# A change to a kernel

A Trainium2 kernel in Tile. Each change is traced through the code before it is run; then its result is given, and at the end why.

## The inputs

From the reference program:

~~~python
D_MODEL = 1024
BATCH = 1
SEQ = 256
DEPTH = 1
D_MIX = D_MODEL
D_MLSTM = D_MIX // 2
D_DIFF = D_MIX - D_MLSTM
ML_HEADS = 4
ML_HD = D_MLSTM // ML_HEADS
CONV_W = 4
CHUNK = 128
DA_HEADS = 4
DA_VD = D_DIFF // DA_HEADS
DA_QD = DA_VD // 2
Q_BLOCK = 128
REL_BUCKETS = 32
REL_MAX_DIST = 128
N_GROUPS = 4
EXP_PER_GROUP = 8
N_EXPERTS = N_GROUPS * EXP_PER_GROUP
TOP_K_FINE = 2
D_FF_EXP = 512
EPS = 1e-6
SUBLN_EPS = 1e-5
IN_COLS = 3 * D_MLSTM + 3 * D_DIFF
DEPTH_2 = 2
PLE_DIM = 256
D_FF = 2816
ROPE_THETA = 10000.0
RET_THETA = 10000.0
N_NORMS = 7
A_HEADS = 4
A_DK = 128
A_DV = 128
A_CHUNK = 64
B_Q_HEADS = 8
B_KV_HEADS = 2
B_HEAD_DIM = 64
B_WINDOW = 128
B_BLOCK = 128
C_HEADS = 4
C_DK = 256
C_DV = 512
C_CHUNK = 128
N_EVEN = (DEPTH_2 + 1) // 2
N_ODD = DEPTH_2 // 2
A_KW = A_HEADS * A_DK
A_VW = A_HEADS * A_DV
B_QW = B_Q_HEADS * B_HEAD_DIM
B_KW = B_KV_HEADS * B_HEAD_DIM
EVEN_IN = 2 * A_KW + 2 * A_VW + B_QW + 2 * B_KW
EVEN_OUT = A_VW + B_QW
C_KW = C_HEADS * C_DK
def setup_inputs(seed=0):
    out = dict(first_inputs(seed))
    for name, value in second_inputs(seed + 1).items():
        if name != "x":
            out[name + "_2"] = value
    return out
def setup_inputs(seed=0):
    import zlib
    import numpy as np
    out = dict(_drawn_inputs(seed))
    spreads = {}
    factors = {'b_rg': 3.401,
     'b_re': 3.521,
     'hgrn_lb_2': 6.872,
     'conv_b': 5.058,
     'm_norm_g': 3.312,
     'm_skip': 12.664,
     'da_norm_g': 2.976,
     'norm2_g': 2.815}
    for name, (base, spread) in spreads.items():
        noise = np.random.default_rng([zlib.crc32(name.encode()), seed]).standard_normal(out[name].shape)
        drawn = base * np.exp(spread * noise) if base else spread * noise
        out[name] = __import__('jax').numpy.asarray(drawn.astype(out[name].dtype))
    for name, factor in factors.items():
        out[name] = (out[name] * factor).astype(out[name].dtype)
    return out
~~~

## The kernel

This version passes the check below. Parts that the changes do not touch are left out, as marked.

~~~python
import math
from contextlib import ExitStack, contextmanager
import numpy as np
import concourse.bass as bass
import concourse.tile as tile
from concourse import mybir
F32 = mybir.dt.float32
F32R = mybir.dt.float32r
I32 = mybir.dt.int32
U32 = mybir.dt.uint32
AF = mybir.ActivationFunctionType
OP = mybir.AluOpType
AX = mybir.AxisListType.X
PSUM = bass.MemoryType.PSUM
S, D = 256, 1024
NE, EPG, NG, SLOT = 32, 8, 4, 64
# ... lines 17 to 19 left out
RP = 2
# ... lines 21 to 24 left out
P_C0 = P_A + P_E * NE
def _const_tables():
# ... lines 27 to 41 left out
    put("iota64", np.tile(1 + np.arange(SLOT), (128, 1)))
    put("pmod", (1 + p % SLOT)[:, None])
# ... lines 44 to 89 left out
_ROW = [("bmg", 8), ("lqk", 256), ("br", 36), ("onorm", 128), ("sinks", 8), ("ronorm", 512), ("post", D)]
# ... lines 91 to 99 left out
def _layout(i):
# ... lines 101 to 117 left out
    gu = np.stack([eg.reshape(NE, 8, 128, 2, 256), eu.reshape(NE, 8, 128, 2, 256)], axis=4)
    ex = cat([gu.reshape(NE, 8, 128, PW), ed.reshape(NE, 4, 128, PW)], axis=1)
# ... lines 120 to 130 left out
    qb = qb.reshape(D, 8, 64)[:, perm].reshape(D, 512)
    kv = cat([kb, vb], axis=1)
    ob = weo[512:].reshape(8, 64, D)[perm].reshape(512, D)
# ... lines 134 to 150 left out
    W = c(W.reshape(n // RP, RP, 128, PW).transpose(0, 2, 1, 3).reshape(n // RP, 128, RP * PW))
    def col(v):
        return v.reshape(-1, 128).T
    prm = {
# ... lines 155 to 159 left out
        "wr": cat([i["w_re"][0].reshape(D, 32), i["w_rg"][0]], axis=1).reshape(8, 128, 36)
# ... lines 161 to 174 left out
    return {
        "w": W,
        "xt": c(i["x"][0].T.reshape(8, 128, S).transpose(1, 0, 2)),
        "prm": c(cat([prm[k] for k, _ in _PRM], axis=1)),
        "prm2": c(cat([prm2[k] for k, _ in _PRM2], axis=1)),
        "row": c(cat([row[k].reshape(-1) for k, _ in _ROW])[None]),
# ... lines 181 to 190 left out
class Turn:
    def __init__(self, K, gain, nxt, half=False, gate=None):
        self.K, self.g, self.nxt, self.f, self.gate = K, gain, nxt, 4.0 if half else 1.0, gate
        self.z = K.tw.tile([128, 8, S], F32, name="z")
        self.wait, self.adds = [], []
        self.acc = None
    def bank(self, c, y):
        K, nc = self.K, self.K.nc
        n = y.shape[1]
        cs = slice(c, c + n)
        z = self.z[:, cs, :]
        if self.gate is not None:
            nc.scalar.activation(z, y, AF.Sigmoid)
            nc.vector.tensor_tensor(z, z, self.gate[:, cs, :], op=OP.mult)
            self.later(lambda: self.squares(c, z), c + n == 8)
            if c + n == 8:
                for f in self.adds:
                    f()
        else:
            self.squares(c, y)
            self.later(lambda: [nc.scalar.activation(z[:, i, :], y[:, i, :], AF.Copy, scale=self.g[:, c + i:c + i + 1])
                                for i in range(n)], c + n == 8)
# ... lines 213 to 216 left out
    def squares(self, c, y):
        K, nc = self.K, self.K.nc
        n = y.shape[1]
        sq = K.tw.tile([128, S], F32, name="sq7")[:, None, :] if c == 7 else K.tw.tile([128, 2, S], F32, name="sq", bufs=2)[:, :n, :]
        nc.scalar.activation(sq, y, AF.Square)
        if c == 0:
            self.acc = K.tw.tile([128, S], F32, name="zacc")
            (nc.vector if self.gate is None else nc.gpsimd).tensor_tensor(self.acc, sq[:, 0, :], sq[:, 1, :], op=OP.add)
        elif c < 7:
            def add(eng):
                for i in range(n):
                    eng.tensor_tensor(self.acc, self.acc, sq[:, i, :], op=OP.add)
            if self.gate is None:
# ... lines 230 to 234 left out
        else:
            self.last = sq[:, 0, :]
    def finish(self):
        K, nc = self.K, self.K.nc
        K.warm(3 if self.gate is None else 12)
        r = K.cols([self.acc, self.last], self.f)
        if self.gate is not None:
# ... lines 242 to 248 left out
        R = K.spread(r)
        if self.gate is not None:
            K.ahead(4)
        K.warm(3)
        def step(c):
            z = self.z[:, c, :]
            nc.vector.tensor_tensor(z, z, R, op=OP.mult)
            if self.gate is None:
# ... lines 257 to 269 left out
class Kern:
# ... lines 271 to 273 left out
    CAP = SLOT
    def __init__(self, ctx, tc, A):
# ... lines 276 to 283 left out
        self.gp = ctx.enter_context(tc.tile_pool(name="glob", bufs=1))
        ctx.enter_context(tc.manual_schedule())
        self.X = Halves(self.gp)
        self.acc = self.gp.tile([128, S], F32, name="acc")
# ... lines 288 to 322 left out
    def slot(self, r):
        return r[0].tile([128, RP * PW], F32, name=r[2])
    def load(self, eng=None):
# ... lines 326 to 328 left out
        for q in range(len(self.rings) - 1 if i < P_C0 // RP else 0, -1, -1):
# ... lines 330 to 348 left out
    def raw(self):
        if not self.pieces:
            t, self.cur = self.ring.pop(0)
            self.pieces = [t[:, i * PW:(i + 1) * PW] for i in range(RP)]
# ... lines 353 to 387 left out
    def nap(n):
        for _ in range(n):
            yield
    def pump(self, n=None):
        for _ in range(min(n or self.PUMP, len(self.side))):
# ... lines 393 to 430 left out
    def run(self, gen):
        for _ in gen:
# ... lines 433 to 449 left out
    def xT_tiles(self):
        if self.xw is None:
            return [self.slot(self.rings[2]).rearrange("p (c s) -> p c s", c=8).bitcast(F32R) for _ in range(2)]
        return (self.xw.tile([128, 8, S], F32R, name="xh"), self.xw.tile([128, 8, S], F32R, name="xl"))
    def cols(self, accs, f=1.0, eps=1e-6, vr=None):
        nc = self.nc
        p = self.bank()
        for t in range(2):
            for i, a in enumerate(accs):
                self.mm(p[:, t:t + 1], a[:, t * 128:(t + 1) * 128], self.k["ones"][:, 0:1],
                        start=i == 0, stop=i == len(accs) - 1)
        v, r = vr or [self.tw.tile([128, 2], F32, name=n, bufs=2) for n in ("cv", "cr")]
        nc.vector.tensor_scalar(v, p[:, :2], f / D, f * eps, op0=OP.mult, op1=OP.add)
        nc.gpsimd.tensor_tensor(r, v, self.k["mhalf"][:, :2], op=OP.pow)
        return r
# ... lines 465 to 471 left out
    def prepare(self, gain, norm=True, step=None, more={}):
        nc, X = self.nc, self.X
        hi, lo = self.xT = self.xT_tiles()
        def low(c):
            if gain is None:
                nc.vector.tensor_tensor(lo[:, c, :], X[:, c, :], hi[:, c, :].bitcast(F32), op=OP.subtract)
            else:
                nc.vector.scalar_tensor_tensor(lo[:, c, :], X[:, c, :], gain[:, c:c + 1], hi[:, c, :].bitcast(F32),
                                               op0=OP.mult, op1=OP.subtract)
        def squares(c):
            if c == 0:
                nc.scalar.activation(self.acc, X[:, c, :], AF.Square)
# ... lines 484 to 486 left out
            nc.gpsimd.tensor_tensor(self.acc, self.acc, q, op=OP.add)
        for c in range(8):
# ... lines 489 to 493 left out
            if c:
                low(c - 1)
            if c in more and self.left:
                self.split(more[c])
        low(7)
        if 8 in more and self.left:
            self.split()
    def warm(self, n):
        p = self.bank()
        for _ in range(n):
            self.mm(p, self.zero[:, :128], self.zero, start=True, stop=True)
    def begin(self, side=4):
        b = [self.bank() for _ in range(2)]
        w = [self.take() for _ in range(4)]
# ... lines 508 to 511 left out
        for i0 in range(0, 4, side):
# ... lines 513 to 515 left out
            for c in range(8):
                if c == 7 and i0 + side == 4 and not self.norm:
                    self.r = self.cols([self.acc])
# ... lines 519 to 536 left out
    def reach(self):
        R = self.tw.tile([128, S], F32, name="R")
# ... lines 539 to 545 left out
    def out(self, n):
        b = [self.bank() for _ in range(n)]
# ... lines 548 to 568 left out
    def bank(self):
        return self.ps.tile([128, 512], F32, name="pb")
    def block1(self):
        nc, tc, A = self.nc, self.tc, self.A
        with ExitStack() as cx:
            self.xw = None
            self.tw = cx.enter_context(tc.tile_pool(name="twA", bufs=1))
# ... lines 576 to 578 left out
            dp = cx.enter_context(tc.tile_pool(name="dramA", bufs=1, space=bass.MemoryType.DRAM))
# ... lines 580 to 598 left out
            mqk = t4([128, D], "a")
# ... lines 600 to 627 left out
            bd = dp.tile([4, 128 * 384], F32, name="bd")
# ... lines 629 to 632 left out
            wk = cw.enter_context(tc.tile_pool(name="wkA", bufs=2, side="right"))
# ... lines 634 to 637 left out
            def conv(h, pc):
                acc = cact[:, h, :]
                w = pr["convw"][:, 4 * h:4 * h + 4]
                nc.vector.tensor_scalar(acc, pc[:, :S], w[:, 3:4], pr["convb"][:, h:h + 1], op0=OP.mult, op1=OP.add)
                for j in (2, 1, 0):
                    o = 3 - j
                    nc.vector.scalar_tensor_tensor(acc[:, o:], pc[:, :S - o], w[:, j:j + 1], acc[:, o:],
                                                   op0=OP.mult, op1=OP.add)
                return acc
# ... lines 647 to 727 left out
            def mheads(hs, v, mT, hn, mv):
                for h in hs:
# ... lines 730 to 741 left out
                    wt = wk.tile([128, 384], F32, name="wt")
                    yield
                    nc.vector.scalar_tensor_tensor(wt, p[:, :384], 128.0 ** -0.5, e, op0=OP.mult, op1=OP.mult)
                    yield
                    p = bank()
                    self.mm(p[:, 0:129], wt[:, :128], vtok[:, 0, h, :], start=True, stop=True)
                    self.mm(p[:, 256:385], wt[:, 128:256], vtok[:, 0, h, :], start=True, stop=False)
                    self.mm(p[:, 256:385], wt[:, 256:384], vtok[:, 1, h, :], start=False, stop=True)
# ... lines 750 to 862 left out
            pvm = [bank() for _ in range(2)]
# ... lines 864 to 876 left out
            zs = self.sq
# ... lines 878 to 901 left out
                ready.add(h)
                if h == 0:
                    self.side.append(heads((0, 2)))
                if h == 1:
                    self.side.append(heads((1, 3)))
            pvd = [bank() for _ in range(2)]
            self.run(self.tok(pvd, xT, 512))
            for t in range(2):
                nc.vector.tensor_scalar(vd[:, t, :], pvd[t], rc[:, t:t + 1], None, op0=OP.mult)
            ready.add("v")
            pz = []
            for hh in (0, 2):
                p = bank()
                for h in (hh, hh + 1):
                    self.feat(p[:, (h - hh) * S:(h - hh + 1) * S], xT)
                    self.pump()
                pz.append(p)
            self.rings[2][1] = 2
            self.fill()
            for i, p in enumerate(pz):
                o = zs[:, 2 * i:2 * i + 2, :]
                self.scaled(o, two(p), R)
                nc.scalar.activation(o, o, AF.Sigmoid)
            ready.add("z")
            po = self.out(4)
            self.X = Halves(self.gp)
            xr = []
            def reload(tag):
                t = t4([128, 4, S], tag)
                c = 4 * len(xr)
                nc.scalar.dma_start(t, A["xt"][:, c:c + 4, :])
                xr.append(t)
            def close(c, y):
                b = c // 2
                o = self.X[:, 2 * b:2 * b + 2, :]
                nc.vector.tensor_tensor(o, xr[b // 2][:, 2 * (b % 2):2 * (b % 2) + 2, :], y, op=OP.add)
                sq = self.sq[:, 2 * (b % 2):2 * (b % 2) + 2, :]
                nc.scalar.activation(sq, o, AF.Square)
                if b == 0:
                    nc.gpsimd.tensor_tensor(self.acc, sq[:, 0, :], sq[:, 1, :], op=OP.add)
                elif b < 3:
                    for i in range(2):
                        nc.gpsimd.tensor_tensor(self.acc, self.acc, sq[:, i, :], op=OP.add)
                else:
                    nc.vector.tensor_tensor(sq[:, 0, :], sq[:, 0, :], sq[:, 1, :], op=OP.add)
            for c in (4, 5, 6, 7, 0, 1):
                while c not in done:
                    self.pump()
                self.down(po, ym[c] if c < 4 else yd[c - 4], self.piece())
                self.pump()
                if c == 7:
                    reload("a")
            self.drain()
            cw.close()
            self.add_ring(self.cx, 3, "right")
            for _ in range(3):
                self.load(nc.gpsimd)
            reload("c")
            self.ahead(2)
            self.tail(po, [(ym[c], self.take()) for c in (2, 3)], close)
    def ahead_of_experts(self, cx):
        self.cx = cx
        ep = cx.enter_context(self.tc.tile_pool(name="early", bufs=1))
        self.x = ep.tile([128, 2, D], F32, name="x")
        self.sq = ep.tile([128, 4, S], F32, name="sq")
        self.lg = ep.tile([128, 2, 40], F32, name="lg")
        self.vr = [ep.tile([128, 2], F32, name=n) for n in ("rsv", "rs")]
        self.wr, self.br, self.n2 = (ep.tile([128, n], F32, name=f"early{i}") for i, n in enumerate((288, 36, 8)))
    def early_loads(self, pr):
        nc, r = self.nc, self.A["row"]
        a, n = _RA["br"]
        nc.scalar.dma_start(self.br, bass.AP(tensor=r.tensor, offset=r.offset + a, ap=[[0, 128], [1, n]]))
        nc.vector.tensor_copy(self.n2, pr["norm2"])
        nc.gpsimd.memset(self.lg[:, :, 36:], -3e38)
        nc.vector.tensor_tensor(self.wr.rearrange("p (c e) -> p c e", c=8), pr["wr"].rearrange("p (c e) -> p c e", c=8),
                                pr["norm2"][:, :, None].to_broadcast([128, 8, 36]), op=OP.mult)
    def moe(self):
        nc, tc, A, k = self.nc, self.tc, self.A, self.k
        with ExitStack() as cx:
            one = cx.enter_context(tc.tile_pool(name="oneB", bufs=1))
# ... lines 982 to 996 stand in the diff
                sel = sels[g] = wk.tile([128, 2, 4, SLOT], F32R, name="sel")
                xgs[g] = self.x.rearrange("p t (a s) -> p (t a) s", s=S) if g % 2 else xg
                for t in range(2):
                    nc.vector.tensor_tensor(sel[:, t], rk[:, t, 4 * g:4 * g + 4, None].to_broadcast([128, 4, SLOT]),
                                            k["iota64"][:, None, :].to_broadcast([128, 4, SLOT]), op=OP.is_equal)
            with ExitStack() as cr:
                rp = cr.enter_context(tc.tile_pool(name="rt", bufs=1))
                bank = self.bank
                lg, rs = self.lg, self.vr[1]
                pl, tok = [bank() for _ in range(2)], []
                def logits(cs):
                    for c in cs:
                        for t in range(2):
                            self.mm(pl[t][:, :36], self.X[:, c, t * 128:(t + 1) * 128], self.wr[:, 36 * c:36 * c + 36],
                                    start=c == 0, stop=c == 7)
                def rows(c0):
                    for t in range(2):
                        q, cs = bank(), slice(c0 * 128, c0 * 128 + 512)
                        for c in range(4):
                            self.mm(q[:, c * 128:(c + 1) * 128], self.X[:, c0 + c, t * 128:(t + 1) * 128], k["ident"],
                                    start=True, stop=True)
                        nc.scalar.activation(h2[0][:, t, cs], q, AF.Copy)
                        tok.append((t, cs, q))
# ... lines 1020 to 1032 stand in the diff
                ex = rp.tile([128, 2, 2 + NG], F32, name="ex")
                nc.scalar.activation(ex[:, 0, 0:1], self.zero[:, :1].bitcast(F32), AF.Exp)
                nc.gpsimd.tensor_copy(gate[:, :, 32], rs)
                mg = rp.tile([128, 2, 8], F32, name="mg")
                ig = rp.tile([128, 2, 8], U32, name="ig")
                fg = rp.tile([128, 2], F32, name="fg")
                oh = rp.tile([128, 2, NG], F32, name="oh")
                i8 = k["iota8"]
                for t in range(2):
                    nc.vector.max(mg[:, t, :], lg[:, t, 32:])
                for t in range(2):
                    nc.vector.max_index(ig[:, t, :], mg[:, t, :], lg[:, t, 32:])
                nc.vector.tensor_copy(fg, ig[:, :, 0])
                nc.vector.tensor_tensor(oh, i8[:, None, :NG].to_broadcast([128, 2, NG]),
                                        fg[:, :, None].to_broadcast([128, 2, NG]), op=OP.is_equal)
                pd = rp.tile([128, 2, NG, EPG], F32, name="pd")
                le = rp.tile([128, 2, EPG], F32, name="le")
                nc.vector.tensor_tensor(pd, lg[:, :, :32].rearrange("p t (g e) -> p t g e", g=NG),
                                        oh[:, :, :, None].to_broadcast([128, 2, NG, EPG]), op=OP.mult)
                nc.vector.tensor_reduce(le, pd.rearrange("p t g e -> p t e g"), axis=AX, op=OP.add)
                me = rp.tile([128, 2, 8], F32, name="me")
                ie = rp.tile([128, 2, 8], U32, name="ie")
                fe = rp.tile([128, 2, 2], F32, name="fe")
                for t in range(2):
                    nc.vector.max(me[:, t, :], le[:, t, :])
                for t in range(2):
                    nc.vector.max_index(ie[:, t, :], me[:, t, :], le[:, t, :])
                nc.vector.tensor_copy(fe, ie[:, :, :2])
                o1 = rp.tile([128, 2, 2, EPG], F32, name="o1")
                nc.vector.tensor_tensor(o1, i8[:, None, None, :].to_broadcast([128, 2, 2, EPG]),
                                        fe[:, :, :, None].to_broadcast([128, 2, 2, EPG]), op=OP.is_equal)
                a8 = rp.tile([128, 2, EPG], F32, name="a8")
                nc.vector.tensor_tensor(a8, o1[:, :, 0, :], o1[:, :, 1, :], op=OP.add)
                as_ = rp.tile([128, 2, 32], F32, name="as")
                def spot(dst, src):
                    nc.vector.tensor_tensor(dst.rearrange("p t (g e) -> p t g e", g=NG),
                                            src[:, :, None, :].to_broadcast([128, 2, NG, EPG]),
                                            oh[:, :, :, None].to_broadcast([128, 2, NG, EPG]), op=OP.mult)
                spot(as_, a8)
                p = bank()
                self.mm(p[:, 0:32], k["stri"], as_[:, 0, :], start=True, stop=True)
                self.mm(p[:, 32:64], k["ones"], as_[:, 0, :], start=True, stop=False)
                self.mm(p[:, 32:64], k["stri"], as_[:, 1, :], start=False, stop=True)
                pm = bank()
                for t in range(2):
                    self.mm(pm[:1, :32], k["ones"][:, 0:1], as_[:, t, :], start=t == 0, stop=t == 1)
                low(2)
                nc.vector.scalar_tensor_tensor(rk, p[:, :64].rearrange("p (t e) -> p t e", t=2), 1.0, as_,
                                               op0=OP.add, op1=OP.mult)
                m1 = rp.tile([1, 1], F32, name="m1")
                nc.vector.tensor_reduce(m1, pm[:1, :32], axis=AX, op=OP.max)
                nc.vector.tensor_copy(mi, m1)
                nc.vector.memset(mf, 0.0)
                p = bank()
                for t in range(2):
                    self.mm(p[:32, t * 128:(t + 1) * 128], rk[:, t, :], k["ident"], start=True, stop=True)
                self.warm(6)
                select(0)
                sg = rp.tile([128, 2], F32, name="sg")
                w12 = rp.tile([128, 2, 2], F32, name="w12")
                g8 = rp.tile([128, 2, EPG], F32, name="g8")
                nc.vector.tensor_tensor(ex[:, :, 2:], lg[:, :, 32:36], mg[:, :, 0:1].to_broadcast([128, 2, NG]), op=OP.subtract)
                nc.vector.tensor_tensor(ex[:, :, 0:1], me[:, :, 1:2], me[:, :, 0:1], op=OP.subtract)
                nc.gpsimd.memset(ex[:, :, 1:2], 0.0)
                nc.scalar.activation(ex, ex, AF.Exp)
                low(3)
                nc.vector.tensor_reduce(sg, ex[:, :, 2:], axis=AX, op=OP.add)
                nc.vector.scalar_tensor_tensor(sg, ex[:, :, 0], 1.0, sg, op0=OP.add, op1=OP.mult)
                nc.vector.reciprocal(sg, sg)
                nc.vector.tensor_copy(w12[:, :, 0], sg)
                nc.vector.tensor_tensor(w12[:, :, 1], ex[:, :, 0], sg, op=OP.mult)
                nc.vector.tensor_tensor(o1, o1, w12[:, :, :, None].to_broadcast([128, 2, 2, EPG]), op=OP.mult)
                nc.vector.tensor_tensor(g8, o1[:, :, 0, :], o1[:, :, 1, :], op=OP.add)
# ... lines 1106 to 1113 stand in the diff
                for cc in (c, c + 1):
                    for t in range(2):
                        for q in range(2):
                            self.mm(p[:, (cc - c) * S:(cc - c + 1) * S], h2[q][:, t, cc * 128:(cc + 1) * 128],
                                    sels[g][:, t].rearrange("p a b -> p (a b)"),
                                    start=t == 0 and q == 0, stop=t == 1 and q == 1)
                for cc in (c, c + 1):
                    nc.scalar.activation(xgs[g][:, cc, :], p[:, (cc - c) * S:(cc - c + 1) * S], AF.Copy,
                                         scale=self.n2[:, cc:cc + 1])
            def prep(e):
                g, j = divmod(e, 4)
                p = self.bank()
                self.mm(p[:, :S], k["ident"][:32, e:e + 1].to_broadcast([32, 128]), rkT, start=True, stop=True)
                for t in range(2):
                    for q in range(2):
                        self.mm(p[64 * q:64 * q + 64, S:S + 2], sels[g][:, t, j].bitcast(F32), gate[:, t, e::32 - e],
                                start=t == 0, stop=t == 1)
                slt = wk.tile([128, S], F32R, name="slt")
                gs = wk.tile([128, 2], F32, name="gs")
                nc.vector.tensor_scalar(slt, p[:, :S], k["pmod"], None, op0=OP.is_equal)
                nc.vector.tensor_copy(gs, p[:, S:S + 2])
                slot[e] = slt, gs
            def combine(e, slt, b):
                for c in (2 * b, 2 * b + 1):
                    for q in range(2):
# ... lines 1139 to 1147 stand in the diff
                if j == 0 and e + 4 < NE:
# ... lines 1149 to 1154 stand in the diff
                                r[:, q * 512:(q + 1) * 512], start=c == 0, stop=c == 7)
                    self.raw_done()
                slt, gs = slot.pop(e)
                nc.scalar.activation(hid, gu[:, :256], AF.Silu, scale=gs[:, 1:2])
                nc.vector.scalar_tensor_tensor(hid, gu[:, 256:], gs[:, 1:2], hid, op0=OP.mult, op1=OP.mult)
                if g + 1 in sels:
                    gather(g + 1, 2 * j)
                if last:
                    combine(*last, 0)
                    combine(*last, 1)
                p = self.bank()
                for b in range(2):
                    self.mm(p[:, b * 128:(b + 1) * 128], hid[:, b * 128:(b + 1) * 128], k["ident"], start=True, stop=True)
                nc.vector.tensor_copy(hT, p[:, :S].rearrange("p (a b) -> p a b", a=2))
                if e + 1 < NE:
                    prep(e + 1)
                if last:
                    combine(*last, 2)
                    combine(*last, 3)
                y = [self.bank() for _ in range(2)]
                for q in range(2):
                    for b in range(2):
                        r = self.raw()
                        for n in range(2):
                            self.mm(y[n][64 * q:64 * q + 64], hT[:, b, 64 * q:64 * q + 64], r[:, n * 512:(n + 1) * 512],
                                    start=b == 0, stop=b == 1)
                        self.raw_done()
# ... lines 1182 to 1187 stand in the diff
                    xs = [one.tile([128, 8, S], F32R, name="xs" + q, tag="h2" + q) for q in "hl"]
                    for c in range(0, 8, 2):
                        self.hilo(*[t[:, c:c + 2, :] for t in xs], self.X[:, c:c + 2, :])
                if e == NE - 3:
                    for c in range(8):
                        for t in xs:
# ... lines 1194 to 1200 stand in the diff
            d, res, gc, u = (self.sq[:, i, :] for i in range(4))
            res = res[:, :64].rearrange("p (t e) -> p t e", t=2)
            nc.vector.scalar_tensor_tensor(res, rk, float(self.CAP), gate[:, :, :32], op0=OP.is_gt, op1=OP.mult)
# ... lines 1204 to 1217 stand in the diff
                nc.gpsimd.dma_start(gc, gd[bass.ds(e, 1)].rearrange("o t p -> o (t p)").to_broadcast([128, S]))
                def weights(i):
                    nc.gpsimd.dma_start(wt, A["w"][bass.ds(e * (P_E // RP) + (P_EXP0 // RP + i), 1)]
                                        .rearrange("o p (r c) -> (o p) r c", r=RP))
                for i in range(4):
                    weights(i)
                    for r in range(RP):
                        c = i * RP + r
                        for t in range(2):
                            for q in range(2):
                                self.mm(banks[2 * t + q], h2T[:, c, t * 128:(t + 1) * 128], wt[:, r, q * 512:(q + 1) * 512],
                                        start=c == 0, stop=c == 7)
                for t in range(2):
                    for q in range(2):
                        p = banks[2 * t + q]
                        nc.scalar.activation(hid[:, t, q, :], p[:, :256], AF.Silu)
                        nc.vector.tensor_tensor(hid[:, t, q, :], hid[:, t, q, :], p[:, 256:], op=OP.mult)
                for f in range(4):
                    for t in range(2):
                        self.mm(spare[:, t * 128:(t + 1) * 128], hid[:, t, f // 2, (f % 2) * 128:(f % 2) * 128 + 128],
                                k["ident"], start=True, stop=True)
                    nc.vector.tensor_copy(hT[:, f, :], spare[:, :S])
                for i in range(2):
                    weights(4 + i)
                    for r in range(RP):
                        f = i * RP + r
                        for c in range(8):
                            self.mm(banks[c // 2][:, (c % 2) * S:(c % 2 + 1) * S], wt[:, r, c * 128:(c + 1) * 128],
                                    hT[:, f, :], start=f == 0 and c % 2 == 0, stop=f == 3 and c % 2 == 1)
                for c in range(8):
                    nc.vector.tensor_tensor(u, banks[c // 2][:, (c % 2) * S:(c % 2 + 1) * S], gc, op=OP.mult)
                    nc.vector.tensor_tensor(self.X[:, c, :], self.X[:, c, :], u, op=OP.add)
    def block2(self, parts=None, first=True):
        tc = self.tc
        with ExitStack() as cx:
            self.LA = self.LC
            self.sp, self.old, self.rings = None, self.rings[1:3], self.rings[:1]
            self.xw = cx.enter_context(tc.tile_pool(name="xwC", bufs=1))
            self.tw = cx.enter_context(tc.tile_pool(name="twC", bufs=1))
            self.left, self.pend = RP * self.ntiles - max(P_C0, RP * self.first_tile), []
            todo = parts or [s for l in range(2) for s in
                             (("ffn", l, 0), ("even",) if l == 0 else ("odd",), ("ffn", l, 2), ("ple", l))]
            if first:
                self.first(todo[0])
            else:
                self.enter(todo[0])
            for s, n in zip(todo, todo[1:] + [None]):
                getattr(self, s[0])(*s[1:], n)
    def pre_of(self, s):
        return {"ffn": lambda: self.pre[s[1], s[2]], "even": lambda: self.pre[0, 1], "odd": lambda: self.pre[1, 1],
                "ple": lambda: None}[s[0]]()
    def enter(self, nxt, step=None):
        self.ahead()
        self.prepare(self.pre_of(nxt), nxt[0] != "ple", step)
    def first(self, nxt):
        nc, X, tw = self.nc, self.X, self.tw
        hi, lo = self.xT = self.xT_tiles()
        g = tw.tile([128, 8], F32, name="fg")
        nc.gpsimd.tensor_tensor(g, self.pre_of(nxt), self.normf, op=OP.mult)
        n2 = tw.tile([128, 8], F32, name="fn2")
        nc.gpsimd.tensor_tensor(n2, self.normf, self.normf, op=OP.mult)
        ps = [p.rearrange("p (c s) -> p c s", c=2) for p in self.sums]
        self.split(nc.gpsimd)
        self.split(nc.gpsimd)
        for b in range(5):
            for c in range(2 * b, 2 * b + 2):
                if b < 4:
                    nc.scalar.activation(hi[:, c, :], ps[b][:, c % 2, :], AF.Copy, scale=g[:, c:c + 1])
            for c in range(2 * b - 2, 2 * b):
                if b:
                    nc.vector.scalar_tensor_tensor(lo[:, c, :], ps[b - 1][:, c % 2, :], g[:, c:c + 1],
                                                   hi[:, c, :].bitcast(F32), op0=OP.mult, op1=OP.subtract)
        for _ in range(2):
            self.split()
        q = []
        pq = tw.tile([128, 3, S], F32, name="fpq")
        def squares(b):
            cs = slice(2 * b, 2 * b + 2)
            nc.scalar.activation(X[:, cs, :], ps[b], AF.Copy)
            q.append(tw.tile([128, 2, S], F32, name="sq", bufs=2))
# ... lines 1298 to 1307 left out
        def norm():
# ... lines 1309 to 1316 left out
            nc.vector.tensor_scalar(m, p[:, :4], 1.0 / D, None, op0=OP.mult)
# ... lines 1318 to 1325 left out
            R = tw.tile([128, S], F32, name="R1")
# ... lines 1327 to 1338 left out
    def ffn(self, l, j, nxt):
        nc, tc = self.nc, self.tc
        with ExitStack() as cx:
# ... lines 1342 to 1345 left out
            wk = cx.enter_context(tc.tile_pool(name="wffn", bufs=2))
            b = self.begin(2 if self.norm else 4)
            pre, held = [], []
            if self.norm:
                self.LA = 2
                pre = [self.bank() for _ in range(2)]
# ... lines 1352 to 1357 left out
            _, R = self.reach()
# ... lines 1359 to 1405 left out
    def project(self, l):
        nc = self.nc
        self.pp = self.pw.tile([128, 8, S], F32, name="pp")
        w = [self.take() for _ in range(2)]
# ... lines 1410 to 1426 left out
    def last(self, l):
# ... lines 1428 to 1430 left out
        for _ in self.proj:
            pass
        y = [self.bank() for _ in range(4)]
# ... lines 1434 to 1449 left out
        w = [self.take() for _ in range(2)]
# ... lines 1451 to 1483 left out
    def ple(self, l, nxt):
# ... lines 1485 to 1487 left out
        for _ in self.proj:
# ... lines 1489 to 1498 left out
        turn = self.turn(self.gain[l, 3], nxt, gate=self.pp)
# ... lines 1500 to 1523 left out
    def early_even(self):
        nc, A, one = self.nc, self.A, self.pw
# ... lines 1526 to 1536 left out
        def ang(a, _):
# ... lines 1538 to 1552 left out
    def even(self, nxt):
        nc, tc, A, k = self.nc, self.tc, self.A, self.k
        with ExitStack() as cx:
            one = cx.enter_context(tc.tile_pool(name="oneE", bufs=1))
            wk = cx.enter_context(tc.tile_pool(name="wkE", bufs=2))
# ... lines 1558 to 1581 left out
            def hgrn(h):
# ... lines 1583 to 1623 left out
                ub = [self.bank() for _ in range(2)]
# ... lines 1625 to 1682 left out
            def qtrans():
# ... lines 1684 to 1694 left out
                for _ in range(3):
# ... lines 1696 to 1758 left out
            def pair(width=512):
                b = [self.bank() for _ in range(2)]
# ... lines 1761 to 1776 left out
            for _ in range(2):
# ... lines 1778 to 1797 left out
            yy = [[yT[j][:, c, :] for j in range(2)] for c in range(8)]
            for c in range(6):
                while c not in ready:
                    self.pump()
                self.down(y, yy[c], self.piece())
# ... lines 1803 to 1807 left out
            self.tail(y, [(yy[c], self.take()) for c in (6, 7)], turn.bank)
# ... lines 1809 to 1811 left out
        nc, A, one = self.nc, self.A, self.pw
# ... lines 1813 to 1825 left out
    def odd(self, nxt):
        nc, tc, A, k = self.nc, self.tc, self.A, self.k
        with ExitStack() as cx:
            one = cx.enter_context(tc.tile_pool(name="oneO", bufs=1))
            wk = cx.enter_context(tc.tile_pool(name="wkO", bufs=2))
# ... lines 1831 to 1838 left out
            yy, done = {}, set()
# ... lines 1840 to 1845 left out
            def retain(h, q, kk, v, g):
# ... lines 1847 to 1855 left out
                o = [self.bank() for _ in range(2)]
# ... lines 1857 to 1878 left out
                yy[h] = [[yT[j][:, c, :] for j in range(2)] for c in range(4)]
                done.add(h)
                yield
            def out(h, n=4):
                while h not in done:
                    self.pump()
                for c in range(n):
                    self.down(y, yy[h][c], self.piece())
            for h in range(4):
# ... lines 1888 to 1901 left out
                b = [self.bank() for _ in range(2)]
# ... lines 1903 to 1906 left out
                b = [self.bank() for _ in range(2)]
# ... lines 1908 to 1918 left out
            self.tail(y, [(yy[3][c], self.take()) for c in (2, 3)], turn.bank)
            turn.finish()
        self.px.close()
def build(ctx, tc, A):
    K = Kern(ctx, tc, A)
# ... lines 1924 to 1928 left out
def kernel(**inputs):
# ... lines 1930 to 1936 left out
    A["out"] = nc.dram_tensor("out_0_dram", (S, D), F32, kind="ExternalOutput").ap()
# ... lines 1938 to 1940 left out
    return np.ascontiguousarray(r.results[0]["out_0_dram"].reshape(1, S, D))
~~~

## The check

Each version is built for the chip and then run in the instruction-level simulator with its race detector on. The run must end, and the outputs must be finite and agree with the reference within bounds. A version can fail by a data race, a semaphore race, a deadlock, NaN or inf, wrong values, a read of memory that it has not written, or a refusal by the build. The simulator fills memory that was never written with NaN and refuses most reads of bytes that still belong to an earlier tile. Tile gives a tile its slot at its first write; tiles of one tag take their slots in the order in which the code first writes them, while other ready work may be reordered; a deadlock over slots is found when the kernel is built. The race detector takes semaphore waits and drains, with what follows from them, as order. Queue order serves between TensorE's matmuls and transposes, except in the row-tile case below; on another engine it does not order a compute instruction's write after an earlier compute instruction's read, whatever the distance. It also counts as data races, when nothing orders them, two engines on one PSUM bank and 32-partition quadrant, reads included; two matmuls from different row tiles of one tiling mode into one bank and quadrant; and two Pool instructions in which different Q7 cores both read or both write the same 16 partitions, the cores being counted from each operand's start partition. A wait on an engine's compute instruction covers its earlier compute instructions. Most reads of SBUF or PSUM bytes last written under another tensor's name are refused, padding included.

## Change 1, to the kernel above

~~~diff
--- before.py
+++ after.py
@@ -982,15 +982,15 @@
             dp = cx.enter_context(tc.tile_pool(name="dramB", bufs=1, space=bass.MemoryType.DRAM))
             self.add_ring(cx, self.EXTRA_B)
             self.fill()
-            h2 = (one.tile([128, 2, D], F32R, name="h2h"), one.tile([128, 2, D], F32R, name="h2l"))
+            h2 = (one.tile([128, 2, D], F32R, name="h2h", tag="h2h"), one.tile([128, 2, D], F32R, name="h2l", tag="h2l"))
             rkT = one.tile([32, S], F32, name="rkT")
             rk = one.tile([128, 2, 32], F32, name="rk")
             gate = one.tile([128, 2, 33], F32, name="gate")
             mi = one.tile([1, 1], I32, name="mi")
             mf = one.tile([1, 1], F32, name="mf")
             wk = cx.enter_context(tc.tile_pool(name="wkB", bufs=2))
-            xg = wk.tile([128, 8, 4 * SLOT], F32, name="xg", bufs=1)
-            over = wk.tile([128, 2 * D], F32, name="over", tag="yy", bufs=1)
+            xg = wk.tile([128, 8, 4 * SLOT], F32, name="xg", tag="xg", bufs=1)
+            yy = wk.tile([128, 2, 2, 512], F32R, name="yy", bufs=1)
             hid, hT = self.sq[:, 0, :], self.sq[:, 1, :].rearrange("p (a b) -> p a b", a=2)
             sels, xgs, slot = {}, {}, {}
             def select(g):
@@ -1020,13 +1020,11 @@
                 def low(n):
                     t, cs, q = tok[n]
                     nc.vector.tensor_tensor(h2[1][:, t, cs], q, h2[0][:, t, cs].bitcast(F32), op=OP.subtract)
-                logits(range(6))
+                logits(range(8))
+                self.cols([self.acc, self.sq[:, 2, :]], vr=self.vr)
                 rows(0)
-                logits((6, 7))
                 low(0)
-                self.cols([self.acc, self.sq[:, 2, :]], vr=self.vr)
                 rows(4)
-                low(1)
                 for t in range(2):
                     nc.vector.scalar_tensor_tensor(lg[:, t, :36], pl[t][:, :36], rs[:, t:t + 1], self.br,
                                                    op0=OP.mult, op1=OP.add)
@@ -1106,8 +1104,6 @@
                 spot(gate[:, :, :32], g8)
                 nc.vector.tensor_copy(rkT, p[:32, :S])
             acc = self.sums = [self.bank() for _ in range(4)]
-            self.overflow(dp, rk, gate, mi, acc, self.bank(), xg, over)
-            yy = wk.tile([128, 2, 2, 512], F32R, name="yy", tag="yy", bufs=1)
             nc.scalar.activation(mf, mf, AF.Silu)
             def gather(g, c):
                 p = self.bank()
@@ -1139,9 +1135,8 @@
                         self.mm(acc[b][:, (c % 2) * S:(c % 2 + 1) * S],
                                 yy[:, q, c // 4, (c % 4) * 128:(c % 4) * 128 + 128], slt,
                                 start=e == 0 and q == 0 and c % 2 == 0, stop=e == NE - 1 and c % 2 == 1 and q == 1)
-            for c in range(0, 8, 2):
-                gather(0, c)
-            prep(0)
+            gather(0, 0)
+            gather(0, 2)
             last = None
             for e in range(NE):
                 g, j = divmod(e, 4)
@@ -1149,6 +1144,10 @@
                     select(g + 1)
                 gu = self.bank()
                 for c in range(8):
+                    if e == 0 and c in (2, 4):
+                        gather(0, c + 2)
+                    if e == 0 and c == 6:
+                        prep(0)
                     r = self.raw()
                     for q in range(2):
                         self.mm(gu[64 * q:64 * q + 64], xgs[g][:, c, j * SLOT:(j + 1) * SLOT],
@@ -1182,6 +1181,10 @@
                 for n in range(2):
                     self.hilo(yy[:, 0, n, :], yy[:, 1, n, :], y[n], gs[:, 0:1])
                 last = e, slt
+                if e == NE - 5:
+                    room = [wk.tile([128, 2 * D], F32, name="wto", tag="xg", bufs=1)]
+                    room += [one.tile([128, 2 * D], F32, name="over" + q, tag="h2" + q) for q in "hl"]
+                    self.overflow(dp, rk, gate, mi, [self.bank() for _ in range(4)], *room)
                 if e == NE - 4:
                     eye = wk.tile([128, 128], F32R, name="eye", tag="xg", bufs=1)
                     nc.vector.tensor_copy(eye, k["ident"])
@@ -1194,7 +1197,7 @@
                             self.mm(acc[c // 2][:, (c % 2) * S:(c % 2 + 1) * S], eye, t[:, c, :], start=False, stop=False)
             for b in range(4):
                 combine(*last, b)
-    def overflow(self, dp, rk, gate, mi, banks, spare, wt, hT):
+    def overflow(self, dp, rk, gate, mi, banks, wt, hT, h2T):
         nc, tc, A, k = self.nc, self.tc, self.A, self.k
         over = nc.values_load(mi[0:1, 0:1], min_val=0, max_val=S)
         with tc.If(over > self.CAP):
@@ -1204,14 +1207,15 @@
             gd = dp.tile([32, 2, 128], F32, name="gd")
             for t in range(2):
                 nc.gpsimd.dma_start(gd[:, t, :].rearrange("e p -> p e"), res[:, t, :], allow_slow_non_contiguous=True)
-            h2T = self.x.rearrange("p t (a s) -> p (t a) s", s=S)
+            h2T = h2T.rearrange("p (a s) -> p a s", s=S)
+            spare = banks[0]
             for t in range(2):
                 nc.vector.tensor_scalar(d[:, t * 128:(t + 1) * 128], k["ident"], self.vr[1][:, t:t + 1], None, op0=OP.mult)
             self.mm(spare[:, :S], k["ones"], d, start=True, stop=True)
             for c in range(8):
                 nc.vector.scalar_tensor_tensor(h2T[:, c, :], self.X[:, c, :], self.n2[:, c:c + 1], spare[:, :S],
                                                op0=OP.mult, op1=OP.mult)
-            wt = wt.rearrange("p a s -> p (a s)").rearrange("p (r c) -> p r c", r=RP)
+            wt = wt.rearrange("p (r c) -> p r c", r=RP)
             hid = hT[:, :D].rearrange("p (t q f) -> p t q f", t=2, q=2)
             hT = hT[:, D:].rearrange("p (f s) -> p f s", f=4)
             with tc.For_i(0, NE, 1) as e:
~~~

### Trace

1. The diff, hunk by hunk.
 - Hunk 1: explicit tags `h2h` and `h2l` for the two h2 tiles and `xg` for `xg`. The tile `over` (tag `yy`) goes, and `yy` is made here instead, [128, 2, 2, 512] F32R.
 - Hunk 2: `logits(range(6))` and `logits((6, 7))` become one `logits(range(8))`. `self.cols` moves before `rows(0)`. The line `low(1)` is removed. PSUM tiles `pl` and `tok`, SBUF tile `h2[1]`.
 - Hunk 3: the overflow call and the old `yy` line leave the place before the expert loop.
 - Hunk 4: four gathers and `prep(0)` become `gather(0, 0)` and `gather(0, 2)`.
 - Hunk 5: inside expert 0, gathers run at c = 2 and 4 and `prep(0)` at c = 6.
 - Hunk 6: at e = NE - 5 = 27, `wto` (tag `xg`), `overh` and `overl` (tags `h2h`, `h2l`) and four banks are made, and overflow is called.
 - Hunks 7 and 8: the overflow signature, `h2T` view, `spare = banks[0]`, `wt` view.

2. Hunk 1, sizes. `h2` is 2*1024 words, 8192 bytes per partition; `overh`/`overl` are 2*D words, 8192 bytes; `xs` is 8*256 words, 8192 bytes. `xg` is 8*256 words and `wto` 2048 words, both 8192 bytes. `yy` is 2*2*512 words, 8192 bytes, equal to the old `over`. No tag grows, so space does not move.

3. Hunk 2, the order of `cols`. It reads `self.acc` and `self.sq[:, 2, :]` and writes `self.vr`, whose second tile is `rs`. The readers of `rs` are the `lg` lines after `rows(4)` and the copy to `gate[:, :, 32]`, both still later. Banks at the peak, if none were released: `pl` 2, `cols` 1, `rows(0)` 2, `rows(4)` 2, seven in all. The early matmuls close on that; `logits` still starts at c = 0 and stops at c = 7 on each `pl[t]`.

4. Hunk 2, the removed `low(1)`. `rows(c0)` runs t = 0, 1 and appends `(t, cs, q)`. After `rows(0)`: tok[0] = (0, 0:512), tok[1] = (1, 0:512). After `rows(4)`: tok[2] = (0, 512:1024), tok[3] = (1, 512:1024). Each `low(n)` is the writer `nc.vector.tensor_tensor(h2[1][:, t, cs], q, ...)`. Calls after the change: `low(0)` in the hunk, `low(2)` after the `pm` matmuls, `low(3)` after the Exp. Does another printed line call `low(1)` or write `h2[1][:, 1, 0:512]`? The old hunk spans lines 1020 to 1032, thirteen lines, and the new one eleven: two logits lines became one and `low(1)` went, with `cols` only moved. Lines 1033 to 1105 are printed in full and hold just `low(2)` and `low(3)`. `rows` writes `h2[0]` only. The region therefore has no writer: 128 partitions, t = 1, words 0 to 511.

5. Who reads that region? `gather` multiplies `h2[q][:, t, cc * 128:(cc + 1) * 128]` for t in 0, 1 and q in 0, 1. With `gather(0, 0)`: cc = 0, t = 1, q = 1 reads `h2[1][:, 1, 0:128]`; cc = 1 reads words 128 to 255. `gather(0, 2)` reads words 256 to 511 of the same row. `gather(0, 4)` and `gather(0, 6)` read words 512 to 1023, which `low(3)` wrote. So the first matmul with t = 1, q = 1 in the first gather consumes bytes that this tile never received. Could an earlier tenant supply them? `h2l` takes its slot at its first write, by `low(0)`, in a pool opened in `moe`; any bytes beneath are either never written, hence NaN, or another tensor's, whose read is refused. The path is unconditional, ahead of every expert.

6. Hunks 4 and 5, gather order in expert 0. Chunk c reads `xgs[0][:, c, ...]`. Chunks 0 and 1 come from `gather(0, 0)`, 2 and 3 from `gather(0, 2)`, 4 and 5 from the gather at c = 2 (`c + 2` = 4), 6 and 7 from the gather at c = 4 (`c + 2` = 6). `prep(0)` at c = 6 fills `slot[0]` before `slot.pop(e)` after the loop. Banks there are `gu` plus short-lived ones beside the four in `acc`. Each chunk has a writer in time.

7. Hunk 6, lifetimes at e = 27, which is g = 6, j = 3. Even groups use `xg`, odd ones `self.x`. The gu matmuls of e = 27 are the last reads of `xg`, and group 7 lives in `self.x`. `gather(7, 6)` at j = 3 is the last read of `h2`. Overflow follows both in code, so `wto`, `overh` and `overl` take dead slots, and `eye` and `xs` follow them at e = 28. Does `self.sq` collide, being both `hid`/`hT` and `d, res, gc, u`? The y matmuls of e = 27 have consumed `hT`, and e = 28 rewrites both in full. `xs` is built from `self.X` at e = 28, after overflow has added into it.

8. Banks in overflow: four new ones beside the four in `acc`, eight in all, the PSUM count. `gu`, the transposing `p`, the `prep` bank and `y` of e = 27 have all had their readers before the call. An open accumulation in `acc` is not hurt by a start elsewhere: the Trainium skill's page on PSUM says a first matmul clears the written-bits of its own bank only, on the quadrants it writes. `spare = banks[0]` is read into `h2T` before the loop, then written as gate/up output, read by Silu and multiply, reused for transposes, copied to `hT`, and then restarted at f = 0, c = 0. Those uses follow one another on tracked tiles.

9. Hunks 7 and 8, shapes. `h2T.rearrange("p (a s) -> p a s", s=S)` gives [128, 8, 256]. `wt` as `(r c)` with r = 2 gives c = 1024, enough for columns up to 1023. `hT[:, :D]` becomes [128, 2, 2, 256], and the rest [128, 4, 256]. The operands stay F32, as `self.x`, `xg` and `over` were, and GpSimd only issues the DMAs here. All agree.

10. Weighing. The relocation of overflow and the staggered gathers close on lifetimes and banks. The dropped `low(1)` leaves a quarter of the low-part tile, `h2[1][:, 1, 0:512]`, without a writer, and the first gather reads it on every schedule and every input. The forecast is a refused read, or NaN from unwritten memory at that same read; the cause is reading memory not written, ahead of any value comparison.

Verdict before the run: it reads memory that it has not written, or goes out of bounds (chance of passing: 3 in 100).

### Result

The version read memory that it had not written, or went out of bounds.

~~~text
RuntimeError: Attempt to read data for sbuf tensor h2l_1633 (id: 209) accessed memory that's potentially conflicting with
  - w2_1353 (line 361, 
~~~

## Trying a fix

Steps 4 and 5 already found this: `low(1)` is gone, so the second half of `h2[1]`'s early columns has no writer. The message's h2l_1633 (id: 209) is that tile; w2_1353, created at line 361, is the tensor beneath its bytes. The message is cut there.

~~~diff
--- before.py
+++ after.py
@@ -1026,4 +1026,5 @@
                 low(0)
                 rows(4)
+                low(1)
                 for t in range(2):
                     nc.vector.scalar_tensor_tensor(lg[:, t, :36], pl[t][:, :36], rs[:, t:t + 1], self.br,
~~~

With `low(1)` back after `rows(4)`, four `low` calls cover both token halves and both column halves of `h2[1]` before any gather. Its bank has not been handed on, and the count there stays at seven, so no slot wait is added. `cols` stays early and the gathers stay staggered. The risk left is a second fault hidden behind the first read: the moved overflow takes reused tags and all eight banks, though its lifetimes close on paper. Chance of passing: 85 in 100.

The patched version passed the check.

The pass confirms that the missing writer was the fault and that the rest of change 1 holds in the simulator; the patched version was not run on a chip. The patch cures the fault and gives up one part of the change, since the subtraction stands before the `lg` lines again. By the code, a place next to `low(2)`, or elsewhere after `rows(0)` and ahead of `gather(0, 0)`, would also supply the writer. The run does not say whether the body of `tc.If(over > self.CAP)` was entered.

## Why change 1 failed

Most reads of bytes last written under another tensor's name are refused; the rule comes from the check's statement. Before the change the four calls `low(0)` to `low(3)` wrote every part of `h2[1]` ahead of the first gather, so nothing left by an earlier tenant was in reach.

A chip would be harmed too: by the code, the leftover bytes, if finite, would enter as the low part of columns 0 to 511 of every token of the second half (t = 1) that an expert takes. Not run.

The trace in hindsight. Steps 4 and 5 decided it: the listing of `low` calls against the four `tok` entries, then the first reader. Step 10's "a refused read, or NaN" left open which; the message settles it as a refused read. Step 8 took four banks to be free at the call beside the four held in `acc`; the patched version keeps the moved overflow call and builds, which bears that out. Step 3's list of the readers of `rs` is one short: overflow reads it too, as `self.vr[1][:, t:t + 1]`, but later still, so the step's conclusion stands.

To carry over. When a change moves or removes calls that each fill one part of a tile, list the parts against the remaining calls and check that every part that is read still has a writer before its first read.
